# A change to a kernel

A Trainium2 kernel in raw Bass. Each change is traced through the code before it is run; then its result is given, and at the end why.

## The inputs

From the reference program:

~~~python
D_MODEL = 1024
BATCH = 1
SEQ = 1024
DEPTH = 1
N_META = 16
D_INNER = 2 * D_MODEL
D_ATTN = D_INNER // 4
D_CONV = D_INNER // 4
D_SSM = D_INNER // 2
ATTN_HEADS = 4
ATTN_QK_DIM = D_ATTN // (2 * ATTN_HEADS)
ATTN_V_DIM = 2 * ATTN_QK_DIM
SCONV_WIDTH = 3
SSM_HEAD_DIM = 64
SSM_HEADS = D_SSM // SSM_HEAD_DIM
SSM_GROUPS = 4
SSM_STATE = 128
SSM_CONV_WIDTH = 4
SSM_CONV_DIM = D_SSM + 2 * SSM_GROUPS * SSM_STATE
CHUNK = 128
N_PAD = CHUNK - N_META
NORM_EPS = 1e-5
MASK_VALUE = -1e30
IN_SPLIT_SIZES = (D_ATTN, D_ATTN, D_ATTN, D_ATTN,
                  D_CONV, D_CONV, D_CONV, D_CONV,
                  D_SSM, SSM_CONV_DIM, SSM_HEADS)
N_IN = sum(IN_SPLIT_SIZES)
IN_SPLIT_POINTS = tuple(int(s) for s in np.cumsum(IN_SPLIT_SIZES)[:-1])
kernel_name = "hybrid_diffattn_shortconv_ssd_meta"
_drawn_inputs = setup_inputs
def setup_inputs(seed: int = 0) -> dict:
    key = jax.random.key(seed)
    ks = jax.random.split(key, 16)
    nrm = jax.random.normal
    dt0 = jnp.exp(jax.random.uniform(ks[11], (DEPTH, SSM_HEADS), minval=math.log(1e-3), maxval=math.log(1e-1)))
    return {
        "x": nrm(ks[0], (BATCH, SEQ, D_MODEL), jnp.float32),
        "meta_tokens": nrm(ks[1], (N_META, D_MODEL), jnp.float32),
        "norm_w": 1.0 + 0.02 * nrm(ks[2], (DEPTH, D_MODEL), jnp.float32),
        "w_in": nrm(ks[3], (DEPTH, D_MODEL, N_IN), jnp.float32) * D_MODEL ** -0.5,
        "w_out": nrm(ks[4], (DEPTH, D_INNER, D_MODEL), jnp.float32) * D_INNER ** -0.5,
        "attn_lambda": 0.1 * nrm(ks[5], (DEPTH, 4, ATTN_QK_DIM), jnp.float32),
        "attn_norm_w": 1.0 + 0.02 * nrm(ks[6], (DEPTH, ATTN_V_DIM), jnp.float32),
        "sconv_w": nrm(ks[7], (DEPTH, SCONV_WIDTH, D_CONV), jnp.float32) * SCONV_WIDTH ** -0.5,
        "ssm_conv_w": nrm(ks[8], (DEPTH, SSM_CONV_WIDTH, SSM_CONV_DIM), jnp.float32) * SSM_CONV_WIDTH ** -0.5,
        "ssm_conv_b": 0.02 * nrm(ks[9], (DEPTH, SSM_CONV_DIM), jnp.float32),
        "ssm_a_log": jnp.log(jax.random.uniform(ks[10], (DEPTH, SSM_HEADS), minval=1.0, maxval=16.0)),
        "ssm_dt_bias": dt0 + jnp.log(-jnp.expm1(-dt0)),
        "ssm_d": 1.0 + 0.02 * nrm(ks[12], (DEPTH, SSM_HEADS), jnp.float32),
        "ssm_norm_w": 1.0 + 0.02 * nrm(ks[13], (DEPTH, D_SSM), jnp.float32),
        "final_norm_w": 1.0 + 0.02 * nrm(ks[14], (D_MODEL,), jnp.float32),
    }
def setup_inputs(seed=0):
    import zlib
    import numpy as np
    out = dict(_drawn_inputs(seed))
    spreads = {}
    factors = {'norm_w': 2.699,
     'attn_lambda': 23.9,
     'attn_norm_w': 64.0,
     'ssm_conv_b': 29.152,
     'ssm_d': 64.0,
     'ssm_norm_w': 39.976,
     'final_norm_w': 8.251}
    for name, (base, spread) in spreads.items():
        noise = np.random.default_rng([zlib.crc32(name.encode()), seed]).standard_normal(out[name].shape)
        drawn = base * np.exp(spread * noise) if base else spread * noise
        out[name] = __import__('jax').numpy.asarray(drawn.astype(out[name].dtype))
    for name, factor in factors.items():
        out[name] = (out[name] * factor).astype(out[name].dtype)
    return out
~~~

## The kernel

This version passes the check below. Parts that the changes do not touch are left out, as marked.

~~~python
import math
from contextlib import ExitStack
import numpy as np
import concourse.bass as bass
from concourse import mybir
F32 = mybir.dt.float32
F32R = mybir.dt.float32r
BF16 = mybir.dt.bfloat16
ALU = mybir.AluOpType
ACT = mybir.ActivationFunctionType
AX = mybir.AxisListType
P = 128
D = 1024
T = 1024
META = 16
L = META + T
PIECES = 3
PW = 348
LP = PIECES * PW
KD = D // P
N_IN = 7184
HEADS = 4
QK = 64
QB = T // P
CH = QB + 1
SH = 16
R = SH // HEADS
HD = 64
GW = R * HD
OB = 4
XT = D // P
KO = 2 * D // P
HALF = D // 2
EPS = 1e-5
LAM_INIT = 0.8 - 0.6 * math.exp(-0.3 * 0)
MASK = -1e30
O_TOP = 2.0 ** 64
C_Q, C_K, C_V, C_G, C_CB, C_CC, C_CH, C_GC = (512 * n for n in range(8))
C_Z, C_XS, C_B, C_C, C_DT = 4096, 5120, 6144, 6656, 7168
TILES = [(C_Q, P), (C_K, P), (C_V, P), (C_G, P), (C_XS, GW), (C_XS + P, GW), (C_B, P), (C_C, P),
         (C_Z, GW), (C_Z + P, GW), (C_CB, P), (C_CC, P), (C_CH, P), (C_GC, P)]
NT = len(TILES)
(TQ, TK, TV, TG, TXS0, TXS1, TB, TC, TZ0, TZ1, TCB, TCC, TCH, TGC) = range(NT)
PZ = TZ0 * PIECES
PPI = (NT - 2) * PIECES + QB
def first_piece(t):
    return t * PIECES if t <= TZ0 else PZ + QB + (t - TCB) * PIECES
def tile_of(p):
    return divmod(p, PIECES) if p < PZ else (TCB + (p - PZ - QB) // PIECES, (p - PZ - QB) % PIECES)
R_CW, R_CB, R_SW, R_SN, R_NW, R_AN, R_END = 0, 64, 80, 92, 100, 108, 109
def schedule(last):
    out = []
    def add(name, arg=0, d=0):
        if not (last and d):
            out.append((name, arg, d))
    def ahead(name, t, d):
        add(name, t % NT, d + t // NT)
    def half_pieces(tiles, d):
        units = []
        for t in tiles:
            for tc in range(PIECES):
                for h in range(2):
                    p = first_piece(t) + tc
                    u = []
                    if (tc, h) == (0, 0):
                        u += [("load", t + 2, d), ("split", t + 1, d)]
                        if t == TXS0:
                            u.append(("params", 0, d))
                    u.append(("project", (p, h), d))
                    if h == 1:
                        u.append(("piece", p, d))
                        if tc == PIECES - 1 and TXS0 <= t <= TC:
                            u.append(("taps", t, d))
                    if (tc, h) == (1, 0) and TXS0 < t <= TC:
                        u.append(("gate_taps", t - 1, d))
                    units.append(u)
        return units
    def filler(units, slots):
        state = [0, 0.0]
        def fill(weight=1.0):
            state[1] += weight
            while state[0] < len(units) and state[0] < len(units) * state[1] / slots - 1e-9:
                for name, arg, d in units[state[0]]:
                    if name in ("load", "split"):
                        ahead(name, arg, d)
                    else:
                        add(name, arg, d)
                state[0] += 1
        return fill
    fill = filler(half_pieces([TG, TXS0, TXS1, TB, TC], 0), sum(ATT_FILL))
    for s in range(QB + 1):
        f = ATT_FILL[s] / 3
        if s < QB:
            add("scores", (s, 0))
        if s == 0:
            add("turn_v")
        fill(f)
        if s >= 2:
            add("attn_out", s - 2)
        if s >= 1:
            add("turn", s - 1)
        if s < QB:
            add("exp", (s, 0))
        fill(f)
        if s < QB:
            add("scores", (s, 1))
            add("exp", (s, 1))
        if s >= 1 and s < QB:
            add("values", s - 1)
        if s < QB:
            add("mix", s)
        fill(f)
    add("gate_taps", TC)
    add("split", TZ1)
    add("load", TCB)
    add("load", TCC)
    add("z", 1)
    add("values", QB - 1)
    add("decay", 1)
    add("chunk", 0)
    add("z", 2)
    add("attn_out", QB - 1)
    add("store_attn")
    units = [[("z", a, 0)] for a in range(3, QB + 1)]
    units[-1].append(("split", TCB, 0))
    conv = half_pieces([TCB, TCC, TCH, TGC], 0)
    conv[-1].append(("conv", 0, 0))
    if last:
        for n in range(len(conv)):
            if ("split", TGC, 0) in conv[n]:
                conv[n].append(("out_load", 0, 0))
        conv[-1] += [("out_split", n, 0) for n in range(OB)]
        units += conv
    else:
        units += conv + half_pieces([TQ, TK, TV], 1)
    slots = LAST_FILL if last else SCAN_FILL
    fill = filler(units, sum(slots))
    for c in range(1, CH + 3):
        f = slots[c - 1] / 3
        if c < CH:
            add("chunk", c)
# ... lines 142 to 144 left out
        if c - 1 < CH:
            add("scan", c - 1)
            if 0 < c < CH - 1:
                add("carry", c)
        if c + 1 < CH:
            add("decay", c + 1)
        fill(f)
        if 1 <= c - 2 < CH:
            add("ssm_out", c - 2)
        fill(f)
    add("store_ssm")
    return out
ATT_FILL = (2, 2, 2, 2, 2, 2, 2, 2, 2)
SCAN_FILL = (1,) * 10 + (0,)
LAST_FILL = (1,) * 9 + (0, 0)
BODY = schedule(False)
LAST = schedule(True)
AHEAD = [("load", 0, 1), ("load", 1, 1), ("split", 0, 1)] + [s for s in BODY if s[2] == 1 and s[:2] not in (("load", 0), ("load", 1), ("split", 0))]
DVE_OWN = 82
class Chain:
    def __init__(self, sem, per):
        self.sem, self.per, self.base, self.n, self.before = sem, per, 0, 0, None
    def begin(self, i):
        if self.before is None:
            self.before = self.n
        self.base, self.n = self.before + i * self.per, 0
    def end(self):
        assert self.n == self.per, self.n
    def __call__(self, eng, ins):
        self.n += 1
        ins.then_inc(self.sem, 1)
        eng.wait_ge(self.sem, self.base + self.n)
def token_cols(c):
    return (0, META) if c == 0 else (META + P * (c - 1), META + P * c)
def build(nc, x, meta_tokens, norm_w, w_in, w_out, attn_lambda, attn_norm_w, sconv_w, ssm_conv_w,
# ... lines 180 to 184 left out
    with ExitStack() as ctx:
        def sb(name, shape, dt=F32):
            return ctx.enter_context(nc.sbuf_tensor(name, shape, dt))
        def sem(name):
            return ctx.enter_context(nc.semaphore(name))
# ... lines 190 to 196 left out
        taken = [0]
        def part(n):
            taken[0] += n
            return work[:, taken[0] - n:taken[0]]
# ... lines 201 to 216 left out
        y_hi = u_hi[:, :, :].rearrange("p k n -> p (k n)")[:, 0:OB * T].rearrange("p (b n) -> p b n", b=OB)
        y_lo = u_lo[:, :, :].rearrange("p k n -> p (k n)")[:, 0:OB * T].rearrange("p (b n) -> p b n", b=OB)
        wo_raw = w_raw[:, :, :, :].rearrange("p b k n -> p (b k n)").rearrange("p (b n) -> p b n", b=OB)
        wo_hi = w_hi[:, :, :, :].rearrange("p b k n -> p (b k n)").rearrange("p (b n) -> p b n", b=OB)
        wo_lo = w_lo[:, :, :, :].rearrange("p b k n -> p (b k n)").rearrange("p (b n) -> p b n", b=OB)
# ... lines 222 to 225 left out
        conv_b_s = sb("conv_b_s", [P, LP])
        conv_u = sb("conv_u", [P, 2 + LP])
        conv_g = sb("conv_g", [P, LP])
        conv_y = sb("conv_y", [P, T])
# ... lines 230 to 239 left out
        state = sb("state", [P, GW])
# ... lines 241 to 257 left out
        par_cw = sb("par_cw", [P, 4, 4])
        par_cb = sb("par_cb", [P, 4])
        par_cbh = sb("par_cbh", [P, 4])
        par_sw = sb("par_sw", [P, 3])
# ... lines 262 to 275 left out
        def few(n):
            used[0] += n
            return small[:, used[0] - n:used[0]]
# ... lines 279 to 297 left out
        ps = ctx.enter_context(nc.psum_tensor("ps", [P, 8, 512], F32))
# ... lines 299 to 344 left out
        bank_free = [sem("bank_free0"), sem("bank_free1")]
# ... lines 346 to 351 left out
        raw_free = sem("raw_free")
# ... lines 353 to 370 left out
        o_tr = sem("o_tr")
        attn_ok = sem("attn_ok")
        attn_st = sem("attn_st")
        convg_ok = sem("convg_ok")
        convg_st = sem("convg_st")
# ... lines 376 to 380 left out
        x_free = sem("x_free")
# ... lines 382 to 397 left out
        y_lo_ok = sem("y_lo_ok")
        wo_lo_ok = sem("wo_lo_ok")
        out_k = sem("out_k")
        x_res = sem("x_res")
        out_bank = sem("out_bank")
        h_ok = sem("h_ok")
# ... lines 404 to 418 left out
        def _(eng):
            def load_x(r):
                if r >= 2:
                    eng.wait_ge(x_tr, r - 1)
                if r == 0:
                    eng.dma_start(prob[0][0:META, 0:D], meta_tokens).then_inc(x_in[0], 16)
                else:
                    eng.dma_start(prob[r % 2][:, 0:D], x_rows[(r - 1) * P:r * P, :]).then_inc(x_in[r % 2], 16)
# ... lines 427 to 449 left out
            x_tiles = x_rows.rearrange("(t p) d -> p t d", p=P)
            def load_out(half, k, b):
                eng.dma_start(y_raw[:, b, :], y_dram[bass.ds(k * P, P), :]).then_inc(yw_in[b], 16)
                eng.dma_start(wo_raw[:, b, :], w_out_rows[bass.ds(k * P, P), half * HALF:(half + 1) * HALF]).then_inc(yw_in[b], 16)
            def iteration(i, steps):
                for step, a, d in steps:
                    it = i + d
                    if step == "load":
                        at, by = TILES[a]
                        eng.wait_ge(w_lo_ok, it * NT + a + 1)
                        eng.dma_start(w_raw[:, a % 2, :, :], w_in_t[:, :, bass.ds(it * by + at, P)]).then_inc(w_in_ok[a % 2], 16)
                    elif step == "store_attn":
                        eng.wait_ge(attn_ok, it * QB + QB + 1)
                        eng.dma_start(y_dram[bass.ds(it * P, P), :], gate[:, META:L]).then_inc(attn_st, 16)
                    elif step == "conv":
                        eng.wait_ge(convg_ok, it + 2)
                        eng.dma_start(y_dram[bass.ds(it * P + HEADS * P, P), :], conv_y[:, :]).then_inc(convg_st, 16)
                    elif step == "decay":
                        eng.wait_ge(seg_ok, it * QB + max(a - 2, 0) + 1)
                        eng.dma_start(acum_b[:, a % 2, :, :],
                                      acum_dram[bass.ds(it * R, R), a * P:(a + 1) * P].partition_broadcast(P)).then_inc(acum_in[a % 2], 16)
                    elif step == "store_ssm":
                        eng.wait_ge(ys_ok, it * QB + QB + 1)
                        for t in range(2):
                            eng.dma_start(y_dram[bass.ds(it * GW + (2 * HEADS + t) * P, P), :], ys[:, t, :]).then_inc(ssm_st, 16)
                    elif step == "out_load":
                        eng.wait_ge(attn_st, 16 * HEADS + 16)
                        eng.wait_ge(s_done, HEADS * 2 * QB + 1)
                        eng.wait_ge(v_tr, HEADS + 1)
                        eng.wait_ge(w_lo_ok, HEADS * NT + 2)
                        for b in range(OB):
                            load_out(0, b, b)
# ... lines 482 to 484 left out
            iteration(HEADS - 1, LAST)
            def load_group(half, g):
                for b in range(OB):
                    n = half * KO + OB * g + b
                    eng.wait_ge(y_lo_ok, n - OB + 2)
                    eng.wait_ge(wo_lo_ok, n - OB + 2)
                    load_out(half, OB * g + b, b)
            eng.wait_ge(convg_st, 16 * HEADS + 16)
            eng.wait_ge(ssm_st, 32 * HEADS + 16)
            eng.wait_ge(scan_done, HEADS * CH + 1)
            eng.wait_ge(g_ok, HEADS * QB + 1)
            eng.dma_start(w_fin, final_norm_w.partition_broadcast(P)).then_inc(x_res, 16)
            with eng.Fori(1, KO // OB) as g:
# ... lines 498 to 508 left out
        def _(eng):
# ... lines 510 to 523 left out
            eng.memset(m_half[:, :], -0.5).then_inc(consts, 1)
            eng.memset(u_hi[:, :, L:LP].bitcast(F32), 0.0).then_inc(consts, 1)
            eng.memset(u_lo[:, :, L:LP].bitcast(F32), 0.0).then_inc(consts, 1)
            eng.wait_ge(consts, 8)
            def power(n, to, of, rows_=P):
                return eng.tensor_tensor(to[0:rows_, n:n + 1], of[0:rows_, n:n + 1], m_half[0:rows_, :], ALU.pow)
            def x_power(r):
                eng.wait_ge(x_ms, r + 1)
                power(r % 2, rs, ms, META if r == 0 else P).then_inc(x_rs, 1)
            x_power(0)
            for r in range(CH):
# ... lines 535 to 538 left out
                eng.wait_ge(u_hi_ok, r + 1)
                eng.tensor_tensor(u_lo[:, :, a:b], src, u_hi[:, :, a:b].bitcast(F32), ALU.subtract).then_inc(u_lo_ok, 1)
            eng.wait_ge(w_hi_ok, 1)
            eng.tensor_tensor(wd_lo, wd_raw, wd_hi.bitcast(F32), ALU.subtract).then_inc(w_lo_ok, 1)
            def low_w(n, b):
                eng.wait_ge(yw_hi, n + 1)
                eng.tensor_tensor(wo_lo[:, b, :], wo_raw[:, b, :], wo_hi[:, b, :].bitcast(F32), ALU.subtract).then_inc(wo_lo_ok, 1)
            def iteration(i, steps):
                for step, a, d in steps:
                    it = i + d
                    if step == "split":
                        eng.wait_ge(w_hi_ok, it * NT + a + 2)
                        eng.tensor_tensor(w_lo[:, a % 2, :, :], w_raw[:, a % 2, :, :],
                                          w_hi[:, a % 2, :, :].bitcast(F32), ALU.subtract).then_inc(w_lo_ok, 1)
                    elif step == "attn_out":
                        eng.wait_ge(o_ms_ok, it * QB + a + 2)
                        power(0, o_rs, o_ms).then_inc(o_rs_ok, 1)
                    elif step == "chunk" and a < CH - 1:
                        n = META if a == 0 else P
                        eng.wait_ge(xdt_ok, it * CH + a + 1)
                        eng.wait_ge(scan_done, it * CH + max(a - 1, 0) + 1)
                        eng.tensor_tensor(xdd[0:n, a % 2, :].rearrange("p (r d) -> p r d", r=R),
                                          xdt[0:n, a % 2, :].rearrange("p (r d) -> p r d", r=R),
                                          sg[0:n, 2, a, :].unsqueeze(2).to_broadcast([n, R, HD]), ALU.mult).then_inc(xdd_ok, 1)
                    elif step == "carry":
                        eng.wait_ge(state_ok, it * (CH - 1) + a + 1)
                        eng.tensor_tensor(state_d[:, :].rearrange("p (r d) -> p r d", r=R),
                                          state[:, :].rearrange("p (r d) -> p r d", r=R),
                                          sg[:, 4, a, :].unsqueeze(2).to_broadcast([P, R, HD]), ALU.mult).then_inc(sd_ok, 1)
                    elif step == "norm":
                        eng.wait_ge(z_ms_ok, it * QB + a + 1)
                        power(a % 2, z_rs, z_ms).then_inc(z_rs_ok, 1)
                    elif step == "out_split":
                        low_w(a, a)
# ... lines 573 to 583 left out
        def _(eng):
            def x_square(r):
                n = META if r == 0 else P
                eng.wait_ge(x_in[r % 2], 16 * (r // 2 + 1))
                eng.wait_ge(x_ms, max(r - 1, 0))
                eng.wait_ge(x_sq, r)
                eng.activation(th_tile[0:n, 0:D], prob[r % 2][0:n, 0:D], ACT.Square,
                               accum_out=ss[0:n, r % 2:r % 2 + 1]).then_inc(x_sq, 1)
            x_square(0)
            for r in range(CH):
# ... lines 594 to 597 left out
                eng.wait_ge(u_prod, r + 1)
                eng.copy(u_hi[:, :, a:b], src).then_inc(u_hi_ok, 1)
            eng.wait_ge(lam_sum, 1)
            eng.activation(lam_s[:, 2:4], lam_s[:, 0:2], ACT.Exp).then_inc(lam_exp, 1)
# ... lines 602 to 612 left out
            def high(n, b):
                eng.wait_ge(yw_in[b], (n - b) * (32 // OB) + 32)
                eng.copy(y_hi[:, b, :], y_raw[:, b, :])
                eng.copy(wo_hi[:, b, :], wo_raw[:, b, :]).then_inc(yw_hi, 1)
# ... lines 617 to 741 left out
        def _(eng):
# ... lines 743 to 757 left out
            def x_mean(r):
                n = META if r == 0 else P
                eng.wait_ge(x_sq, r + 1)
                eng.tensor_scalar(ms[0:n, r % 2:r % 2 + 1], ss[0:n, r % 2:r % 2 + 1], 1.0 / D, EPS, ALU.mult, ALU.add).then_inc(x_ms, 1)
            def x_scale(r):
                n = META if r == 0 else P
                eng.wait_ge(x_rs, r + 1)
                eng.tensor_scalar(prob[r % 2][0:n, 0:D], prob[r % 2][0:n, 0:D], rs[0:n, r % 2:r % 2 + 1], None, ALU.mult).then_inc(x_n, 1)
# ... lines 766 to 819 left out
            eng.tensor_copy(dt_row[:, 4 * P:8 * P], ps[0:SH, 6, :])
            eng.tensor_copy(dt_row[:, 8 * P:9 * P], ps[0:SH, 7, 0:P]).then_inc(acum_row, 1)
            eng.wait_ge(stat_e, 1)
            own(eng, eng.tensor_scalar(stat[:, 2:4, :, :], stat[:, 2:4, :, :], 0.5, None, ALU.mult))
            eng.wait_ge(acum_st, 16)
            def low_y(n, b):
                eng.wait_ge(yw_hi, n + 1)
                eng.tensor_tensor(y_lo[:, b, :], y_raw[:, b, :], y_hi[:, b, :].bitcast(F32), ALU.subtract).then_inc(y_lo_ok, 1)
            def iteration(i, steps):
                for step, a, d in steps:
# ... lines 830 to 847 left out
                    elif step == "piece":
# ... lines 849 to 852 left out
                        if t == TK:
                            eng.wait_ge(piece_done, it * PPI + a + 2)
                            eng.wait_ge(s_done, it * 2 * QB + 1)
                            eng.tensor_copy(k_t[:, cols], src).then_inc(done, 1)
                        elif t == TG:
                            eng.wait_ge(attn_st, it * 16 + 16)
                            eng.wait_ge(th_ok, it * 6 + tc + 1)
                            eng.scalar_tensor_tensor(gate[:, cols], th_piece[:, a % 2, :], 1.0, src, ALU.add, ALU.mult).then_inc(done, 1)
                        elif t == TCH:
                            eng.wait_ge(piece_done, it * PPI + a + 2)
                            eng.wait_ge(bank_free[(a - PIECES) % 2], it * (PPI // 2) + (a - PIECES) // 2 + 2)
                            c2 = slice(2 + tc * PW, 2 + (tc + 1) * PW)
                            eng.tensor_tensor(conv_u[:, c2], src, conv_u[:, c2], ALU.mult).then_inc(done, 1)
                        elif t == TGC:
                            eng.wait_ge(th_ok, it * 6 + 3 + tc + 1)
                            eng.scalar_tensor_tensor(conv_g[:, cols], th_piece[:, a % 2, :], 1.0, src, ALU.add, ALU.mult).then_inc(done, 1)
                    elif step == "taps":
                        n = a - TXS0
                        dst = (xs[:, 0, :], xs[:, 1, :], b_t, c_t)[n]
                        src = raws[n % 2]
                        for b in range(2):
                            eng.wait_ge(bank_free[b], it * (PPI // 2) + (PIECES * (a + 1) + 1 - b) // 2 + 1)
                        own(eng, eng.tensor_scalar(dst, src[:, 0:LP], par_cw[:, 0, n:n + 1], par_cb[:, n:n + 1], ALU.mult, ALU.add))
                        for j in range(1, 4):
                            ins = eng.scalar_tensor_tensor(dst, src[:, j:j + LP], par_cw[:, j, n:n + 1], dst, ALU.mult, ALU.add)
                            if j < 3:
                                own(eng, ins)
                        ins.then_inc(raw_free, 1)
                    elif step == "gate_taps":
                        n = a - TXS0
                        dst = (xs[:, 0, :], xs[:, 1, :], b_t, c_t)[n]
                        eng.wait_ge(thc_ok, it * 4 + n + 1)
                        eng.scalar_tensor_tensor(dst, th_tile[:, :], 1.0, dst, ALU.add, ALU.mult).then_inc(conv_ok, 1)
                    elif step == "turn_v":
                        eng.wait_ge(v_tr, it + 2)
                        eng.tensor_copy(v_blk[:, 0:4, :], t_ps[0][:, :]).then_inc(v_blk_ok, 1)
                    elif step == "scores":
# ... lines 890 to 893 left out
                        if s > 0:
                            eng.wait_ge(exp_ok, n - 1 + 1)
                        eng.tensor_reduce(mx[:, m:m + 1], s_ps[:, 0:nk], AX.X, ALU.max, negate=True).then_inc(max_ok, 1)
                    elif step == "mix":
                        nk = P * (a + 1) + META
# ... lines 899 to 907 left out
                        eng.tensor_copy(a_t[:, 0:nb, :], t_ps[0][:, 0:nb * P]).then_inc(a_t_ok, 1)
                    elif step == "values":
                        b = a % 2
                        eng.wait_ge(o_done, it * QB + a + 1)
                        own(eng, eng.tensor_scalar(o_n, o_ps[:, P:2 * P], rinv[:, b, 0:1], O_TOP, ALU.mult, ALU.min))
                        eng.tensor_scalar(o_n, o_n, -O_TOP, O_TOP ** -0.5, ALU.max, ALU.mult).then_inc(o_c_ok, 1)
                    elif step == "attn_out":
                        n = it * QB + a
                        b = a % 2
                        eng.wait_ge(o_sq, n + 2)
                        own(eng, eng.tensor_scalar(o_fit[:, :], o_ss[:, :], O_TOP, None, ALU.is_lt))
                        eng.tensor_scalar(o_ms[:, :], o_ss[:, :], 1.0 / P, EPS / O_TOP, ALU.mult, ALU.add).then_inc(o_ms_ok, 1)
                        eng.wait_ge(o_rs_ok, n + 1)
                        eng.tensor_scalar(o_n, o_n, o_rs[:, 0:1], o_fit[:, 0:1], ALU.mult, ALU.mult).then_inc(o_n_ok, 1)
                        eng.wait_ge(o_tr, n + 1)
                        ca, cb = token_cols(a + 1)
                        eng.scalar_tensor_tensor(gate[:, ca:cb], o_ps[:, 2 * P:3 * P], a_norm[:, 0:1], gate[:, ca:cb],
                                                 ALU.mult, ALU.mult).then_inc(attn_ok, 1)
                    elif step == "conv":
                        eng.wait_ge(convg_st, it * 16 + 16)
                        own(eng, eng.tensor_scalar(conv_y[:, :], conv_u[:, META:META + T], par_sw[:, 0:1], None, ALU.mult))
                        for j in range(1, 3):
                            own(eng, eng.scalar_tensor_tensor(conv_y[:, :], conv_u[:, META + j:META + j + T], par_sw[:, j:j + 1],
                                                              conv_y[:, :], ALU.mult, ALU.add))
                        own(eng, eng.tensor_tensor(conv_y[:, :], conv_y[:, :], conv_b_s[:, META:L], ALU.mult))
                        eng.scalar_tensor_tensor(conv_y[:, :], conv_y[:, :], 0.5, conv_g[:, META:L], ALU.mult, ALU.mult).then_inc(convg_ok, 1)
                    elif step == "decay":
                        eng.wait_ge(acum_in[a % 2], it * 64 + 16 * ((a + 1) // 2))
                        eng.wait_ge(scan_done, it * CH + max(a - 1, 0) + 1)
                        for r in range(R):
                            ins = eng.tensor_scalar(lmat[:, a % 2, r, :], acum_b[:, a % 2, r, :], sg[:, 1, a, r:r + 1], 0.0,
                                                    ALU.subtract, ALU.min)
                        ins.then_inc(seg_ok, 1)
                    elif step == "chunk":
# ... lines 942 to 949 left out
                        if a > 0:
                            eng.tensor_tensor(xd[:, b, :].rearrange("p (r d) -> p r d", r=R), x3,
                                              dg[:, :].unsqueeze(2).to_broadcast([P, R, HD]), ALU.mult)
                            own(eng, eng.scalar_tensor_tensor(cbm[:, b, :], x_ps[b][:, 3 * P:4 * P], 0.25, tri[:, :], ALU.mult, ALU.mult))
                        eng.tensor_copy(b_n[0:n, b, :], x_ps[b][0:n, 2 * P:3 * P]).then_inc(x_free, 1)
                        if a > 0:
                            eng.wait_ge(l_ok, it * QB + a)
# ... lines 957 to 959 left out
                    elif step == "z":
# ... lines 961 to 964 left out
                        eng.scalar_tensor_tensor(z_n[:, a - 1, :], th_piece[:, p % 2, 0:GW], 1.0, pb[p % 2][:, 0:GW],
                                                 ALU.add, ALU.mult).then_inc(bank_free[p % 2], 1)
                    elif step == "scan":
                        b = a % 2
                        eng.wait_ge(scan_done, it * CH + a + 2)
                        if a == 0:
                            eng.tensor_copy(state[:, :], st_ps[:, 0:GW]).then_inc(state_ok, 1)
                        elif a < CH - 1:
                            eng.wait_ge(sd_ok, it * (CH - 2) + a)
                            eng.tensor_tensor(state[:, :], state_d[:, :], st_ps[:, 0:GW], ALU.add).then_inc(state_ok, 1)
                        if a > 0:
                            own(eng, eng.tensor_tensor(y_a[:, :].rearrange("p (r d) -> p r d", r=R),
# ... lines 977 to 997 left out
            def add_bank(half, t):
                eng.wait_ge(out_bank, half * QB + t + 1)
                h = h_res[:, t, half * HALF:(half + 1) * HALF]
                eng.tensor_tensor(h, ps[:, t, :], h, ALU.add).then_inc(h_ok, 1)
# ... lines 1002 to 1018 left out
            def finish(t):
                eng.wait_ge(f_rs_ok, t + 1)
                eng.scalar_tensor_tensor(h_res[:, t, HALF:D], h_res[:, t, HALF:D], f_rs[:, t:t + 1], w_fin[:, HALF:D], ALU.mult, ALU.mult).then_inc(f_ok, 1)
# ... lines 1022 to 1028 left out
        def _(eng):
            def turn(dst, src, n=P):
                return eng.transpose(dst, src, ident[0:n, 0:n])
            eng.wait_ge(consts, 8)
# ... lines 1033 to 1042 left out
            eng.wait_ge(lam_row, 1)
            eng.matmul(o_ps[:, 0:1], ones[0:1, :], lam_s[0:1, 5:6], start=True, stop=True).then_inc(lam_pe, 1)
            def project(dst, m, cols, wh, wl, ks=range(KD)):
                terms = [(wh, u_hi), (wh, u_lo), (wl, u_hi)]
                for k in ks:
                    for n, (w, u) in enumerate(terms):
                        ins = eng.matmul(dst, w[:, k, 0:m], u[:, k, cols], start=(k == 0 and n == 0), stop=(k == KD - 1 and n == 2))
                return ins
            eng.wait_ge(u_lo_ok, CH)
            eng.wait_ge(w_lo_ok, 1 + 1)
            for tc in range(PIECES):
                if tc == 2:
                    eng.wait_ge(lam_ok, 1)
                project(ps[0:SH, 5 + tc, 0:PW], SH, slice(tc * PW, (tc + 1) * PW), wd_hi, wd_lo).then_inc(dt_pe, 1)
            eng.wait_ge(dt_row_ok, 1)
            for c in range(CH):
# ... lines 1059 to 1061 left out
            eng.matmul(o_ps[:, 0:CH * SH], tri[:, :], sp[:, 4, :], start=True, stop=True)
            eng.matmul(o_ps[:, CH * SH:2 * CH * SH], ones[:, :], sp[:, 4, :], start=True, stop=True).then_inc(cum_pe, 1)
            eng.wait_ge(acum_ok, 1)
            eng.wait_ge(stat_x, 1)
            for c in range(CH):
                ins = turn(ps[0:SH, 5 + c // 4, (c % 4) * P:(c % 4 + 1) * P], stat[:, 1, c, :])
            ins.then_inc(acum_tr, 1)
            eng.wait_ge(acum_row, 1)
            def iteration(i, steps):
                for step, a, d in steps:
                    it = i + d
                    if step == "project":
                        p, h = a
                        t, tc = tile_of(p)
                        if (tc, h) == (0, 0):
                            eng.wait_ge(w_lo_ok, it * NT + t + 3)
                        if h == 0:
                            eng.wait_ge(bank_free[p % 2], it * (PPI // 2) + p // 2 + 1)
                        ins = project(pb[p % 2][:, 0:PW], P, slice(tc * PW, (tc + 1) * PW), w_hi[:, t % 2], w_lo[:, t % 2],
                                      range(h * KD // 2, (h + 1) * KD // 2))
                        if h == 1:
                            ins.then_inc(piece_done, 1)
                    elif step == "turn_v":
                        for b in range(2):
                            eng.wait_ge(bank_free[b], it * (PPI // 2) + (PIECES * (TV + 1) + 1 - b) // 2 + 1)
                        eng.wait_ge(ys_ok, it * QB + 1)
                        eng.wait_ge(state_ok, it * (CH - 1) + 1)
# ... lines 1089 to 1092 left out
                    elif step == "scores":
                        s, m = a
                        n = it * 2 * QB + 2 * s + m
                        if (s, m) == (0, 0):
                            for b in range(2):
                                eng.wait_ge(bank_free[b], it * (PPI // 2) + PIECES * (TK + 1) // 2 + 1)
                            eng.wait_ge(x_free, it * CH + 1)
                            eng.wait_ge(y_gated, it * QB + 1)
                        eng.wait_ge(exp_ok, n + 1)
                        qa, qb = token_cols(s + 1)
                        q = q_map[m][:, qa:qb]
                        for at in range(0, (s + 1) * P, 512):
# ... lines 1105 to 1107 left out
                            if last:
                                eng.matmul(s_ps[:, s * P:(s + 1) * P], ident_b[:, :], mask_b[:, :], start=False, stop=True)
                        eng.matmul(s_ps[:, (s + 1) * P:(s + 1) * P + META], q, k_t[:, 0:META], start=True, stop=True).then_inc(s_done, 1)
                    elif step == "turn":
                        eng.wait_ge(mix_ok, it * QB + a + 2)
# ... lines 1113 to 1121 left out
                    elif step == "values":
                        eng.wait_ge(a_t_ok, it * QB + a + 2)
                        eng.wait_ge(a_m_ok, it * QB + a + 2)
                        for n in range(a + 1):
                            eng.matmul(o_ps[:, P:2 * P], a_t[:, n, :], v_blk[:, n, :], start=(n == 0), stop=False)
                        eng.matmul(o_ps[:, P:2 * P], a_meta[:, :], v_meta, start=False, stop=True).then_inc(o_done, 1)
                    elif step == "attn_out":
                        eng.wait_ge(o_n_ok, it * QB + a + 1)
                        turn(o_ps[:, 2 * P:3 * P], o_n).then_inc(o_tr, 1)
                    elif step == "chunk":
                        n = META if a == 0 else P
# ... lines 1133 to 1137 left out
                        if a >= 2:
                            eng.wait_ge(x_free, it * CH + a - 1 + 1)
                        for t in range(2):
                            turn(x_ps[b][0:n, t * P:(t + 1) * P], xs[:, t, ca:cb])
# ... lines 1142 to 1145 left out
                    elif step == "z":
                        p = PZ + a - 1
                        ca, cb = token_cols(a)
                        if a == 1:
                            eng.wait_ge(w_lo_ok, it * NT + TZ1 + 2 + 1)
                        eng.wait_ge(bank_free[p % 2], it * (PPI // 2) + p // 2 + 1)
                        terms = [(u_hi, w_hi), (u_hi, w_lo), (u_lo, w_hi)]
                        for k in range(KD):
# ... lines 1154 to 1156 left out
                    elif step == "scan":
# ... lines 1158 to 1168 left out
                            ins = eng.matmul(y_ps[b][:, GW:2 * GW], c_t[:, ca:cb], state[:, :], start=True, stop=True)
                        if a < CH - 1:
                            eng.wait_ge(xdd_ok, it * (CH - 1) + a + 2)
                            eng.wait_ge(x_free, it * CH + a + 2)
                            ins = eng.matmul(st_ps[:, 0:GW], b_n[0:n, b, :], xdd[0:n, b, :], start=True, stop=True)
                        ins.then_inc(scan_done, 1)
                    elif step == "ssm_out":
                        eng.wait_ge(y_n_ok, it * QB + a)
                        eng.wait_ge(ys_ok, it * QB + a - 1 + 1)
                        turn(yt_ps[:, 0:P], y_n[:, a % 2, 0:P])
                        turn(yt_ps[:, P:2 * P], y_n[:, a % 2, P:2 * P]).then_inc(y_tr, 1)
            iteration(-1, AHEAD)
            with eng.Fori(0, HEADS - 1) as i:
                iteration(i, BODY)
            iteration(HEADS - 1, LAST)
            def multiply(n, b, t, first, last):
                terms = [(y_hi, wo_hi), (y_hi, wo_lo), (y_lo, wo_hi)]
                for m, (y, w) in enumerate(terms):
                    ins = eng.matmul(ps[:, t, :], y[:, b, t * P:(t + 1) * P], w[:, b, :], start=(first and m == 0),
                                     stop=(last and m == 2), skip_group_check=True)
                return ins
            def out_tile(n, b, half, first):
                eng.wait_ge(y_lo_ok, n + 2)
                eng.wait_ge(wo_lo_ok, n + 2)
                for t in range(QB):
                    if first and half == 1:
                        eng.wait_ge(h_ok, t + 1)
                    ins = multiply(n, b, t, first, False)
                ins.then_inc(out_k, 1)
            for b in range(2):
                eng.wait_ge(bank_free[b], HEADS * PPI // 2 + 1)
            eng.wait_ge(y_gated, HEADS * QB + 1)
            eng.wait_ge(ys_ok, HEADS * QB + 1)
            for half in range(2):
                for b in range(OB):
                    out_tile(half * KO + b, b, half, b == 0)
                with eng.Fori(1, KO // OB - 1) as g:
                    for b in range(OB):
                        out_tile(half * KO + OB * g + b, b, half, False)
                at = (half + 1) * KO - OB
                for b in range(OB - 2):
                    out_tile(at + b, b, half, False)
                eng.wait_ge(y_lo_ok, at + OB + 1)
                eng.wait_ge(wo_lo_ok, at + OB + 1)
                for t in range(QB):
                    for b in range(OB - 2, OB):
                        ins = multiply(at + b, b, t, False, b == OB - 1)
                    ins.then_inc(out_bank, 1)
_INS = ["x", "meta_tokens", "norm_w", "w_in", "w_out", "attn_lambda", "attn_norm_w", "sconv_w", "ssm_conv_w",
        "ssm_conv_b", "ssm_a_log", "ssm_dt_bias", "ssm_d", "ssm_norm_w", "final_norm_w"]
def kernel(**inputs):
# ... lines 1220 to 1223 left out
    for name in _INS:
        a = np.ascontiguousarray(inputs[name])
        arrays[f"in_{name}"] = a
        args.append(nc.dram_tensor(f"in_{name}", a.shape, mybir.dt.from_np(a.dtype), kind="ExternalInput").ap())
    args.append(nc.dram_tensor("out_0", (1, T, D), F32, kind="ExternalOutput").ap())
    args.append(nc.dram_tensor("y_scratch", (2 * D, T), F32, kind="Internal").ap())
    args.append(nc.dram_tensor("acum_scratch", (SH, CH * P), F32, kind="Internal").ap())
# ... lines 1231 to 1234 left out
~~~

## The check

Each version is built for the chip and then run in the instruction-level simulator with its race detector on. The run must end, and the outputs must be finite and agree with the reference within bounds. A version can fail by a data race, a semaphore race, a deadlock, NaN or inf, wrong values, a read of memory that it has not written, or a refusal by the build. The simulator fills memory that was never written with NaN and refuses most reads of bytes that still belong to an earlier tile.

## Change 1, to the kernel above

~~~diff
--- before.py
+++ after.py
@@ -56,83 +56,94 @@
     def ahead(name, t, d):
         add(name, t % NT, d + t // NT)
     def half_pieces(tiles, d):
-        units = []
+        units = [[] for _ in range(len(tiles) * PIECES * 2)]
+        tail = [[] for _ in range(6)]
+        places = units + tail
+        n = 0
         for t in tiles:
+            units[n] += [("load", t + 2, d), ("split", t + 1, d)]
+            if t == TXS0:
+                units[n].append(("params", 0, d))
             for tc in range(PIECES):
-                for h in range(2):
-                    p = first_piece(t) + tc
-                    u = []
-                    if (tc, h) == (0, 0):
-                        u += [("load", t + 2, d), ("split", t + 1, d)]
-                        if t == TXS0:
-                            u.append(("params", 0, d))
-                    u.append(("project", (p, h), d))
-                    if h == 1:
-                        u.append(("piece", p, d))
-                        if tc == PIECES - 1 and TXS0 <= t <= TC:
-                            u.append(("taps", t, d))
-                    if (tc, h) == (1, 0) and TXS0 < t <= TC:
-                        u.append(("gate_taps", t - 1, d))
-                    units.append(u)
-        return units
+                p = first_piece(t) + tc
+                units[n].append(("project", (p, 0), d))
+                units[n + 1] += [("project", (p, 1), d), ("piece", p, d)]
+                n += 2
+            if TXS0 <= t <= TC:
+                for tap in range(4):
+                    places[n - 1 + tap].append(("taps", (t, tap), d))
+                places[n + 3].append(("gate_taps", t, d))
+            if t == TGC:
+                for part in range(5):
+                    places[n - 1 + part].append(("conv", part, d))
+        return units, tail
     def filler(units, slots):
         state = [0, 0.0]
         def fill(weight=1.0):
             state[1] += weight
             while state[0] < len(units) and state[0] < len(units) * state[1] / slots - 1e-9:
-                for name, arg, d in units[state[0]]:
-                    if name in ("load", "split"):
-                        ahead(name, arg, d)
-                    else:
-                        add(name, arg, d)
+                emit(units[state[0]])
                 state[0] += 1
         return fill
-    fill = filler(half_pieces([TG, TXS0, TXS1, TB, TC], 0), sum(ATT_FILL))
+    def emit(unit):
+        for name, arg, d in unit:
+            if name in ("load", "split"):
+                ahead(name, arg, d)
+            else:
+                add(name, arg, d)
+    units, tail = half_pieces([TG, TXS0, TXS1, TB, TC], 0)
+    units[-1] += [("split", TZ1, 0), ("load", TCB, 0), ("load", TCC, 0)]
+    fill = filler(units, sum(ATT_FILL))
     for s in range(QB + 1):
         f = ATT_FILL[s] / 3
         if s < QB:
             add("scores", (s, 0))
         if s == 0:
             add("turn_v")
-        fill(f)
         if s >= 2:
             add("attn_out", s - 2)
+        fill(f)
         if s >= 1:
             add("turn", s - 1)
         if s < QB:
             add("exp", (s, 0))
+        if s == QB:
+            emit(tail[0])
+            emit(tail[1])
+            add("z", 1)
         fill(f)
         if s < QB:
             add("scores", (s, 1))
             add("exp", (s, 1))
-        if s >= 1 and s < QB:
+        if s >= 1:
             add("values", s - 1)
         if s < QB:
             add("mix", s)
+        if s >= 1:
+            add("o_norm", s - 1)
         fill(f)
-    add("gate_taps", TC)
-    add("split", TZ1)
-    add("load", TCB)
-    add("load", TCC)
-    add("z", 1)
-    add("values", QB - 1)
-    add("decay", 1)
+    add("z", 2)
+    emit(tail[2])
+    emit(tail[3])
+    add("z", 3)
     add("chunk", 0)
-    add("z", 2)
     add("attn_out", QB - 1)
     add("store_attn")
-    units = [[("z", a, 0)] for a in range(3, QB + 1)]
+    add("decay", 1)
+    units = [[("z", a, 0)] for a in range(4, QB + 1)]
     units[-1].append(("split", TCB, 0))
-    conv = half_pieces([TCB, TCC, TCH, TGC], 0)
-    conv[-1].append(("conv", 0, 0))
+    conv, tail = half_pieces([TCB, TCC, TCH, TGC], 0)
     if last:
         for n in range(len(conv)):
             if ("split", TGC, 0) in conv[n]:
                 conv[n].append(("out_load", 0, 0))
-        conv[-1] += [("out_split", n, 0) for n in range(OB)]
         units += conv
     else:
-        units += conv + half_pieces([TQ, TK, TV], 1)
+        more = half_pieces([TQ, TK, TV], 1)[0]
+        for n, unit in enumerate(tail):
+            more[n] += unit
+        tail = []
+        units += conv + more
     slots = LAST_FILL if last else SCAN_FILL
     fill = filler(units, sum(slots))
     for c in range(1, CH + 3):
@@ -152,9 +163,18 @@
         if 1 <= c - 2 < CH:
             add("ssm_out", c - 2)
         fill(f)
+        if c == CH and last:
+            for unit in tail:
+                emit(unit)
+            add("out_split", 0)
+            add("out_split", 1)
+            add("out_begin")
     add("store_ssm")
+    if last:
+        add("out_split", 2)
+        add("out_split", 3)
     return out
-ATT_FILL = (2, 2, 2, 2, 2, 2, 2, 2, 2)
+ATT_FILL = (2, 2, 2, 2, 2, 2, 2, 2, 0)
 SCAN_FILL = (1,) * 10 + (0,)
 LAST_FILL = (1,) * 9 + (0, 0)
 BODY = schedule(False)
@@ -461,7 +481,7 @@
                     elif step == "store_attn":
                         eng.wait_ge(attn_ok, it * QB + QB + 1)
                         eng.dma_start(y_dram[bass.ds(it * P, P), :], gate[:, META:L]).then_inc(attn_st, 16)
-                    elif step == "conv":
+                    elif step == "conv" and a == 4:
                         eng.wait_ge(convg_ok, it + 2)
                         eng.dma_start(y_dram[bass.ds(it * P + HEADS * P, P), :], conv_y[:, :]).then_inc(convg_st, 16)
                     elif step == "decay":
@@ -550,7 +570,7 @@
                         eng.wait_ge(w_hi_ok, it * NT + a + 2)
                         eng.tensor_tensor(w_lo[:, a % 2, :, :], w_raw[:, a % 2, :, :],
                                           w_hi[:, a % 2, :, :].bitcast(F32), ALU.subtract).then_inc(w_lo_ok, 1)
-                    elif step == "attn_out":
+                    elif step == "o_norm":
                         eng.wait_ge(o_ms_ok, it * QB + a + 2)
                         power(0, o_rs, o_ms).then_inc(o_rs_ok, 1)
                     elif step == "chunk" and a < CH - 1:
@@ -867,17 +887,20 @@
                             eng.wait_ge(th_ok, it * 6 + 3 + tc + 1)
                             eng.scalar_tensor_tensor(conv_g[:, cols], th_piece[:, a % 2, :], 1.0, src, ALU.add, ALU.mult).then_inc(done, 1)
                     elif step == "taps":
-                        n = a - TXS0
+                        t, j = a
+                        n = t - TXS0
                         dst = (xs[:, 0, :], xs[:, 1, :], b_t, c_t)[n]
                         src = raws[n % 2]
-                        for b in range(2):
-                            eng.wait_ge(bank_free[b], it * (PPI // 2) + (PIECES * (a + 1) + 1 - b) // 2 + 1)
-                        own(eng, eng.tensor_scalar(dst, src[:, 0:LP], par_cw[:, 0, n:n + 1], par_cb[:, n:n + 1], ALU.mult, ALU.add))
-                        for j in range(1, 4):
+                        if j == 0:
+                            for b in range(2):
+                                eng.wait_ge(bank_free[b], it * (PPI // 2) + (PIECES * (t + 1) + 1 - b) // 2 + 1)
+                            own(eng, eng.tensor_scalar(dst, src[:, 0:LP], par_cw[:, 0, n:n + 1], par_cb[:, n:n + 1], ALU.mult, ALU.add))
+                        else:
                             ins = eng.scalar_tensor_tensor(dst, src[:, j:j + LP], par_cw[:, j, n:n + 1], dst, ALU.mult, ALU.add)
                             if j < 3:
                                 own(eng, ins)
-                        ins.then_inc(raw_free, 1)
+                            else:
+                                ins.then_inc(raw_free, 1)
                     elif step == "gate_taps":
                         n = a - TXS0
                         dst = (xs[:, 0, :], xs[:, 1, :], b_t, c_t)[n]
@@ -911,26 +934,29 @@
                         eng.wait_ge(o_done, it * QB + a + 1)
                         own(eng, eng.tensor_scalar(o_n, o_ps[:, P:2 * P], rinv[:, b, 0:1], O_TOP, ALU.mult, ALU.min))
                         eng.tensor_scalar(o_n, o_n, -O_TOP, O_TOP ** -0.5, ALU.max, ALU.mult).then_inc(o_c_ok, 1)
-                    elif step == "attn_out":
+                    elif step == "o_norm":
                         n = it * QB + a
-                        b = a % 2
                         eng.wait_ge(o_sq, n + 2)
                         own(eng, eng.tensor_scalar(o_fit[:, :], o_ss[:, :], O_TOP, None, ALU.is_lt))
                         eng.tensor_scalar(o_ms[:, :], o_ss[:, :], 1.0 / P, EPS / O_TOP, ALU.mult, ALU.add).then_inc(o_ms_ok, 1)
                         eng.wait_ge(o_rs_ok, n + 1)
                         eng.tensor_scalar(o_n, o_n, o_rs[:, 0:1], o_fit[:, 0:1], ALU.mult, ALU.mult).then_inc(o_n_ok, 1)
-                        eng.wait_ge(o_tr, n + 1)
+                    elif step == "attn_out":
+                        eng.wait_ge(o_tr, it * QB + a + 1)
                         ca, cb = token_cols(a + 1)
                         eng.scalar_tensor_tensor(gate[:, ca:cb], o_ps[:, 2 * P:3 * P], a_norm[:, 0:1], gate[:, ca:cb],
                                                  ALU.mult, ALU.mult).then_inc(attn_ok, 1)
                     elif step == "conv":
-                        eng.wait_ge(convg_st, it * 16 + 16)
-                        own(eng, eng.tensor_scalar(conv_y[:, :], conv_u[:, META:META + T], par_sw[:, 0:1], None, ALU.mult))
-                        for j in range(1, 3):
-                            own(eng, eng.scalar_tensor_tensor(conv_y[:, :], conv_u[:, META + j:META + j + T], par_sw[:, j:j + 1],
+                        if a == 0:
+                            eng.wait_ge(convg_st, it * 16 + 16)
+                            own(eng, eng.tensor_scalar(conv_y[:, :], conv_u[:, META:META + T], par_sw[:, 0:1], None, ALU.mult))
+                        elif a < 3:
+                            own(eng, eng.scalar_tensor_tensor(conv_y[:, :], conv_u[:, META + a:META + a + T], par_sw[:, a:a + 1],
                                                               conv_y[:, :], ALU.mult, ALU.add))
-                        own(eng, eng.tensor_tensor(conv_y[:, :], conv_y[:, :], conv_b_s[:, META:L], ALU.mult))
-                        eng.scalar_tensor_tensor(conv_y[:, :], conv_y[:, :], 0.5, conv_g[:, META:L], ALU.mult, ALU.mult).then_inc(convg_ok, 1)
+                        elif a == 3:
+                            own(eng, eng.tensor_tensor(conv_y[:, :], conv_y[:, :], conv_b_s[:, META:L], ALU.mult))
+                        else:
+                            eng.scalar_tensor_tensor(conv_y[:, :], conv_y[:, :], 0.5, conv_g[:, META:L], ALU.mult, ALU.mult).then_inc(convg_ok, 1)
                     elif step == "decay":
                         eng.wait_ge(acum_in[a % 2], it * 64 + 16 * ((a + 1) // 2))
                         eng.wait_ge(scan_done, it * CH + max(a - 1, 0) + 1)
@@ -1067,6 +1093,21 @@
                 ins = turn(ps[0:SH, 5 + c // 4, (c % 4) * P:(c % 4 + 1) * P], stat[:, 1, c, :])
             ins.then_inc(acum_tr, 1)
             eng.wait_ge(acum_row, 1)
+            def multiply(n, b, t, first, last):
+                terms = [(y_hi, wo_hi), (y_hi, wo_lo), (y_lo, wo_hi)]
+                for m, (y, w) in enumerate(terms):
+                    ins = eng.matmul(ps[:, t, :], y[:, b, t * P:(t + 1) * P], w[:, b, :], start=(first and m == 0),
+                                     stop=(last and m == 2), skip_group_check=True)
+                return ins
+            def out_tile(n, b, half, first, banks=range(QB)):
+                eng.wait_ge(y_lo_ok, n + 2)
+                eng.wait_ge(wo_lo_ok, n + 2)
+                for t in banks:
+                    if first and half == 1:
+                        eng.wait_ge(h_ok, t + 1)
+                    ins = multiply(n, b, t, first, False)
+                if banks[-1] == QB - 1:
+                    ins.then_inc(out_k, 1)
             def iteration(i, steps):
                 for step, a, d in steps:
                     it = i + d
@@ -1172,6 +1213,12 @@
                             eng.wait_ge(x_free, it * CH + a + 2)
                             ins = eng.matmul(st_ps[:, 0:GW], b_n[0:n, b, :], xdd[0:n, b, :], start=True, stop=True)
                         ins.then_inc(scan_done, 1)
+                    elif step == "out_begin":
+                        for b in range(2):
+                            eng.wait_ge(bank_free[b], HEADS * PPI // 2 + 1)
+                        eng.wait_ge(x_free, HEADS * CH + 1)
+                        for b in range(2):
+                            out_tile(b, b, 0, b == 0, range(QB // 2))
                     elif step == "ssm_out":
                         eng.wait_ge(y_n_ok, it * QB + a)
                         eng.wait_ge(ys_ok, it * QB + a - 1 + 1)
@@ -1181,27 +1228,11 @@
             with eng.Fori(0, HEADS - 1) as i:
                 iteration(i, BODY)
             iteration(HEADS - 1, LAST)
-            def multiply(n, b, t, first, last):
-                terms = [(y_hi, wo_hi), (y_hi, wo_lo), (y_lo, wo_hi)]
-                for m, (y, w) in enumerate(terms):
-                    ins = eng.matmul(ps[:, t, :], y[:, b, t * P:(t + 1) * P], w[:, b, :], start=(first and m == 0),
-                                     stop=(last and m == 2), skip_group_check=True)
-                return ins
-            def out_tile(n, b, half, first):
-                eng.wait_ge(y_lo_ok, n + 2)
-                eng.wait_ge(wo_lo_ok, n + 2)
-                for t in range(QB):
-                    if first and half == 1:
-                        eng.wait_ge(h_ok, t + 1)
-                    ins = multiply(n, b, t, first, False)
-                ins.then_inc(out_k, 1)
-            for b in range(2):
-                eng.wait_ge(bank_free[b], HEADS * PPI // 2 + 1)
             eng.wait_ge(y_gated, HEADS * QB + 1)
             eng.wait_ge(ys_ok, HEADS * QB + 1)
             for half in range(2):
                 for b in range(OB):
-                    out_tile(half * KO + b, b, half, b == 0)
+                    out_tile(half * KO + b, b, half, b == 0, range(QB // 2 if half == 0 and b < 2 else 0, QB))
                 with eng.Fori(1, KO // OB - 1) as g:
                     for b in range(OB):
                         out_tile(half * KO + OB * g + b, b, half, False)
~~~

### Trace

1. The diff in order.
- `half_pieces`: taps become four parts and conv five, spread over later units or a six-entry `tail`.
- `schedule`: `attn_out` moves ahead of the first fill, `o_norm` is new, `values`, `z`, `chunk 0` and `decay 1` move, and `ATT_FILL[8]` becomes 0.
- End of the last head: `out_split` 0 and 1, then `out_begin`, at `c == CH`; `out_split` 2 and 3 after `store_ssm`.
- Sync queue: the conv store only for part 4.
- GpSimd: the power step is renamed `o_norm`.
- Vector: `taps`, `o_norm`/`attn_out` and `conv` are split. Buffers: `dst`, `raws`, `o_n`, `o_ps`, `gate`, `conv_y`.
- Tensor: `multiply` and `out_tile` move up, gain `banks`, and `out_begin` writes `ps` banks 0 to 3.

2. Are all parts emitted once? Attention has 5 tiles, so 30 units. For TC, n ends at 30: tap 0 goes to units[29], taps 1, 2, 3 to tail[0], [1], [2], and `gate_taps` to tail[3]. The schedule emits tail[0], tail[1], z 1, later z 2, tail[2], tail[3], z 3, then `chunk 0`. Conv has 24 units: part 0 is in units[23], parts 1 to 4 in tail[0] to [3]. In the body they join TQ's units; in the last head all six tails are emitted at c = 9. z is 1, 2, 3, then 4 to 8. `values` runs s = 1 to 8, so a = 0 to 7. Nothing is missing or doubled.

3. Does `own` still count 82? Per head the split keeps three waited taps per tile (j = 0, 1, 2), four waited conv parts, one in `values` and one in the old `attn_out`, now in `o_norm`. The total is unchanged in BODY and LAST. The conv tail has d = 0, so AHEAD's filter `s[2] == 1` does not take it.

4. Can a tap read its own pending output? `own` increments and waits immediately after taps 0, 1 and 2, so other instructions between parts do not weaken the chain. Tap 3 raises `raw_free`. `gate_taps` waits `thc_ok`; its producer is left out, but the step still follows tap 3 for each tile (places n+3 against n+2). For TXS0 and TXS1 the source `raws[n % 2]` is next overwritten by tile t+2; its pieces come only after six more units, while tap 3 comes three units in. Closed for what is printed.

5. Weight slots: the split of TZ1 (9, slot 1) replaces TC (7, slot 1). It now stands in units[29] behind `project (p,1)` and `piece`, so TC's products precede it on the tensor queue. Load TCB waits `w_lo_ok >= it*14+11`, load TCC 12. Project t waits t+3 and the split's own wait on `w_hi_ok` is a+2, so `w_lo_ok` carries one count more than the printed low-word increments; both load waits then mean the splits of tiles 8 and 9. Both are emitted earlier. No cycle.

6. Gate values: does `attn_out 0` at s = 2, now before that step's fill, meet TG's writes? Slots sum to 16. After s = 0, 3.75 units means 4 issued; after s = 1, 7.5 means 8. TG's six units are all issued. Columns 16 to 144 belong to TG piece 0 (p = 9), whose bank release was already needed by project 11. Closed.

7. `o_n` and the `o_ps` bank. At step s the vector queue runs `attn_out(s-2)`, `turn(s-1)`, `values(s-1)`, `mix(s)`, `o_norm(s-1)`. `values(s-1)` overwrites `o_n` only after `attn_out(s-2)` waited `o_tr`, so the transpose has read it. Could tensor `values(s-1)` write `o_ps` while the vector engine reads columns 2P to 3P? It waits `a_t_ok`, raised by the copy after the transposed probabilities, which follows `attn_out(s-2)` on the vector queue. The Trainium skill's PSUM page makes the conflict per bank and quadrant and calls vector a strict FIFO. In the other direction the `attn_out(s-1)` transpose waits `o_n_ok`, raised after the vector engine has read P to 2P.

8. Does `o_norm` wait on something issued later? It needs `o_sq`, `o_rs_ok` and its own `o_ms_ok`. GpSimd runs `o_norm` at the same place. The producer of `o_sq` on the scalar engine is left out: if it sat under `attn_out` it would now come a step later, and the vector engine could stall. The old vector step names do not decide this, and the diff does not touch that branch; a square belonging to `values` comes earlier and is consistent. It remains open, not a finding.

9. Conv: part 0 waits `convg_st >= it*16+16`, parts 0 to 3 each complete through `own`, part 4 raises `convg_ok`, and the store is gated on `a == 4` alone, so one store per head. The next writes of `conv_u` are in the next head's TCH, after these parts.

10. `out_begin`: which data and banks? At c = 9 all 24 conv units are out, since LAST_FILL sums to 9 by then. `y_hi` lies over `u_hi` and `wo_hi` over `w_hi`; the scalar `out_split` follows TGC's final piece in the list. `out_load` still sits at TCH's first unit, where `("split", TGC, 0)` is. `out_tile` waits `y_lo_ok` and `wo_lo_ok` at 2 and 3; with the same extra starting count, those are tiles 0 and 1. They are produced before `out_begin` in the list, so no cycle.

11. Banks 0 to 3 are opened while `ssm_out 8` is still to come. The waits cover `bank_free >= 4*44/2+1 = 89` on both projection banks and `x_free >= 37`, all 36 chunks. That fits projection banks plus the two `x_ps` banks being 0 to 3. The bank definitions are left out. The last `x_free` stands on the `b_n` copy, after the `xd` and `cbm` reads of `x_ps`. The `y_gated` and `ys_ok` waits remain before banks 4 to 7.

12. Does the accumulation stay whole? Tile 0 opens banks 0 to 3 with `start` (clearing that bank's bits, by the PSUM page), tile 1 adds. Afterwards `range(4, 8)` is used for b = 0 and 1 at half 0: b = 0 starts banks 4 to 7, b = 1 adds, and banks 0 to 3 are not repeated. Tiles 2 and 3 take all eight. `out_k` is raised only if `banks[-1] == 7`: the early `range(4)` gives 3 and raises nothing, so one `out_k` per tile as before. Half 1 keeps its `h_ok` waits.

13. Weighing. No printed line yields a fault. The riskiest new access is `out_begin` writing banks 0 to 3 beside the scan's tail; `eng.wait_ge(x_free, HEADS * CH + 1)` together with the `bank_free` waits closes it if the bank map is as those waits imply. Second is `o_norm`'s wait on an unseen `o_sq` producer, which could only show as a hang. The forecast is a pass.

Verdict before the run: it passes the check (chance of passing: 77 in 100).

### Result

The version passed the check.

## Why change 1 passed

A near version deadlocked:

~~~text
DeadlockException: Deadlock detected!
simulate(): machine quiescent with 14 timeline(s) still parked — deadlock:
  Core 0: ACT waits for PE, PE waits for DVE, DVE waits for ACT.
  The program has branches, so an instruction said to be still to come may never run.
  Core 0: ACT is stuck at I-1926 (EventSemaphore, just before kernel.py:635): piece_done (Sem138) is 176 and must be >= 177. PE I-7472 (Matmult, kernel.py:1075) would add 1, but comes 53 instructions after I-7416, where PE is stuck.
  Core 0: PE is stuck at I-7416 (EventSemaphore, just before kernel.py:1099): bank_free1 (S
~~~

From that version to this one:

~~~diff
--- before.py
+++ after.py
@@ -160,4 +160,8 @@
         if c + 1 < CH:
             add("decay", c + 1)
+        fill(f)
+        if 1 <= c - 2 < CH:
+            add("ssm_out", c - 2)
+        fill(f)
         if c == CH and last:
             for unit in tail:
@@ -166,8 +170,4 @@
             add("out_split", 1)
             add("out_begin")
-        fill(f)
-        if 1 <= c - 2 < CH:
-            add("ssm_out", c - 2)
-        fill(f)
     add("store_ssm")
     if last:
~~~

The easiest place to break is `out_begin`. On the tensor queue it waits `bank_free[b]` for `HEADS * PPI // 2 + 1` = 89, so every projected piece, the last one (43, odd, bank 1) included, must have been released. Those projections share the same queue, so all must be issued earlier.

The filler ensures it. The last head has 5 + 24 = 29 units, and `LAST_FILL` reaches its sum of 9 at c = 9. Here the `if c == CH and last:` block follows the last `fill(f)` of that pass.

The near version put the block ahead of two of these fills. Taking the remaining fill to sit in the left-out lines, 29 × (8 + 1/3) / 9 = 26.85, so 27 units were out and the two halves of piece 43 came after `out_begin`. The message agrees: `piece_done` is 176 and must be 177 (132 + 43 + 2), PE's increment at I-7472 lies behind I-7416, and PE is parked on `bank_free1`. The tensor engine waits for the vector engine's release, which waits for the scalar engine (`yw_hi`), which waits for the projection.

The deciding rule comes from the code and the message: a wait must not stand ahead, on its own queue, of the work that leads to its increment. That order would also run conv parts 1 to 4 before part 0; the message does not report that effect.

On a chip. No chip run of this version is shown, and a pass in the simulator leaves that open.

The trace in hindsight. The forecast was right. Step 10 decided it: all 24 conv units are out by c = 9, before `out_begin`.

Step 9 is false in "The next writes of `conv_u` are in the next head's TCH". TCH multiplies `conv_u[:, c2]` into itself after a wait on piece `a - PIECES`, so TCC's pieces write it first; the conclusion survives.

Step 5 is false in "so TC's products precede it on the tensor queue" as a guard: the split's printed work is on GpSimd, held by `w_hi_ok`, whose producer is left out.

Steps 4, 8 and 11 also rested on left-out lines (`thc_ok` and the writers of `raws`, the `o_sq` producer, the bank map). The pass settles the doubt about a stall in `o_norm`.

To carry over. When a step with a wait for all pieces is moved into a fractionally filled schedule, count the units issued by that exact point and check that none of the awaited work follows it on the same queue.
